# A change to a kernel

A Trainium2 kernel in raw Bass. Each change is traced through the code before it is run; then its result is given, and at the end why.

## The inputs

From the reference program:

~~~python
D_MODEL = 1024
BATCH = 1
SEQ = 1024
DEPTH = 1
DEC_BATCH = 8
DEC_SEQ = 8
PAST_LEN = 4096
PAGE_SIZE = 128
HEAD_DIM = 64
MIX_WIDTH = D_MODEL
RWKV_WIDTH = MIX_WIDTH // 2
ATTN_WIDTH = MIX_WIDTH - RWKV_WIDTH
RWKV_HEADS = RWKV_WIDTH // HEAD_DIM
ATTN_HEADS = ATTN_WIDTH // HEAD_DIM
DECAY_LORA = 32
AAA_LORA = 32
GATE_LORA = 96
RWKV_PROJ = 3 * RWKV_WIDTH + DECAY_LORA + AAA_LORA + GATE_LORA
IN_PROJ = RWKV_PROJ + 3 * ATTN_WIDTH
DILATED = ((128, 1), (512, 4), (2048, 16))
WIN_MAX = 2048
ROPE_THETA = 10000.0
N_GROUPS = 4
EXPERTS_PER_GROUP = 8
N_EXPERTS = N_GROUPS * EXPERTS_PER_GROUP
TOP_K_INNER = 2
EXPERT_FF = 256
PLE_DIM = 256
RMS_EPS = 1e-6
LNX_EPS = 1e-5 * HEAD_DIM
NEG_INF = -1e30
kernel_name = 'hymba_rwkv7_dilated_hmoe_step'
~~~

The reference program's inputs, by name, type and shape:

~~~text
x_prompt: float32 [1, 1024, 1024]
x_sample: float32 [8, 8, 1024]
cache_k_win: float32 [1, 8, 2048, 8, 64]
cache_v_win: float32 [1, 8, 2048, 8, 64]
state_wkv: float32 [1, 8, 8, 64, 64]
state_shift: float32 [1, 8, 1696]
p_prompt: float32 [1, 1, 1024, 256]
p_sample: float32 [1, 8, 8, 256]
norm_mix: float32 [1, 1024]
w_in: float32 [1, 1024, 3232]
mu_shift: float32 [1, 1696]
decay_w0: float32 [1, 512]
decay_w2: float32 [1, 32, 512]
iclr_a0: float32 [1, 512]
iclr_a2: float32 [1, 32, 512]
gate_g2: float32 [1, 96, 512]
k_k: float32 [1, 512]
k_a: float32 [1, 512]
r_k: float32 [1, 8, 64]
lnx_w: float32 [1, 512]
lnx_b: float32 [1, 512]
attn_out_norm: float32 [1, 512]
w_out: float32 [1, 1024, 1024]
norm_ffn: float32 [1, 1024]
router_group_w: float32 [1, 1024, 4]
router_group_b: float32 [1, 4]
router_expert_w: float32 [1, 1024, 32]
router_expert_b: float32 [1, 32]
expert_w_gate: float32 [1, 32, 1024, 256]
expert_w_up: float32 [1, 32, 1024, 256]
expert_w_down: float32 [1, 32, 256, 1024]
norm_ple: float32 [1, 1024]
ple_gate_w: float32 [1, 1024, 1024]
ple_proj: float32 [1, 256, 1024]
norm_final: float32 [1024]
~~~

## The kernel

This version passes the check below. Parts that the changes do not touch are left out, as marked.

~~~python
import numpy as np
import concourse.bass as bass
from concourse import mybir
from contextlib import ExitStack
D = 1024
KD = D // 128
S = 1024
NB, NT = 8, 8
TS = NB * NT
T = S + TS
CW = 64
NC = S // CW
NCH = NC + 1
H, E = 8, 64
# ... lines 15 to 52 left out
def raw_out(act, bank, n, raw, rows=128):
# ... lines 54 to 60 left out
def inputs(nc, g):
    with ExitStack() as ctx:
        sb = lambda n, s: ctx.enter_context(nc.sbuf_tensor(n, s, f32))
        sem = g.sems["inputs"].__getitem__
        bank = g.bank
# ... lines 66 to 75 left out
        with nc.Block() as block:
            @block.sync
            def _(sp):
# ... lines 79 to 93 left out
                for dst, src in g.constants:
                    sp.dma_start(dst, src).then_inc(g.s_const, 16)
# ... lines 96 to 218 left out
def rwkv(nc, g):
    with ExitStack() as ctx:
        sb = lambda n, s: ctx.enter_context(nc.sbuf_tensor(n, s, f32))
# ... lines 222 to 243 left out
        bank = g.bank
# ... lines 245 to 267 left out
        SLOTS = [("a16",), ("start",), ("bonus", 0), ("bonus", 1), ("bonus", 2), ("turn",),
                 ("gm", 0), ("gm", 0), ("bk", 0), ("v", 0), ("z16", 0), ("turned", 0),
                 ("gm", 1), ("gm", 1), ("bk", 1), ("v", 1), ("x16", 0), ("t16", 0),
                 ("gm", 2), ("gm", 2), ("bk", 2), ("v", 2), ("z16", 1), ("turned", 1),
                 ("gm", 3), ("gm", 3), ("bk", 3), ("v", 3), ("x16", 1), ("turned", 2),
# ... lines 273 to 278 left out
        both = lambda x: x.rearrange("p a t -> p (a t)")
# ... lines 280 to 283 left out
        before = lambda j: j - 1 if j >= 1 else None
        after = lambda j: j + 1 if j + 1 < J else None
# ... lines 286 to 312 left out
        with nc.Block() as block:
# ... lines 314 to 368 left out
            def _(pool):
                g.clear(pool, "attention")
            @block.tensor
            def _(pe):
# ... lines 373 to 434 left out
                def slot(j, x):
# ... lines 436 to 502 left out
                    else:
                        c0, m = turned_piece(z[1])
                        if z[0] == "wt":
                            wait_read(pe, j, at[("turned", z[1])])
                        for c in range(c0, c0 + m):
                            for hh in range(2):
                                o = (c - c0) * CW
                                if z[0] == "turned":
# ... lines 511 to 520 left out
                def between(j):
# ... lines 522 to 531 left out
                    if 0 <= j < J:
                        pe.wait_ge(s["b_xev"], PER["x"] * (j + 1))
                        pe.wait_ge(s["b_tev"], PER["t"] * (j + 1))
                        pe.wait_ge(s["v_ev"], 3 * j + 3)
# ... lines 536 to 581 left out
                def products_am(j):
                    pe.wait_ge(s["a_k"], j + 1)
                    pe.wait_ge(s["r_ev"], 3 * j + 3)
                    pe.wait_ge(s["v_ev"], 3 * j + 2)
# ... lines 586 to 667 left out
                def inverse_and_steps(j):
# ... lines 669 to 685 left out
                    if j < J:
                        pe.wait_ge(s["v_ev"], 3 * j + 3)
# ... lines 688 to 725 left out
            def _(act):
# ... lines 727 to 742 left out
                def between(j):
# ... lines 744 to 753 left out
                    def side(z):
# ... lines 755 to 770 left out
                        else:
                            c0, m = SUBS[z[1]] if z[0] == "bv" else turned_piece(z[1])
                            if z == ("turned", 0) and behind:
# ... lines 774 to 807 left out
                    if own:
                        side(("turned", 0))
# ... lines 810 to 836 left out
                    if own:
                        side(("turned", 1))
# ... lines 839 to 845 left out
                    if own:
                        side(("turned", 2))
# ... lines 848 to 1102 left out
                    last.then_inc(s["c_um"], 1)
                    dve.wait_ge(s["c_s"], (NC + 1) * (jp + 1))
                    dve.tensor_tensor(sn[:, :, :], bank[3][:, :].rearrange("p (b e) -> p b e", b=NB), s0[jp % 2][:, :, :], ALU.add)
                    dve.drain()
                    dve.tensor_tensor(sn[:, :, :], sn[:, :, :], seq_gain[:, jp % 2, :].unsqueeze(2).broadcast_to([128, NB, E]), ALU.mult).then_inc(s["d_in"], 1)
                c = PC["mu_r"]
                dve.tensor_scalar(rest[:, :], g.prm[:, c:c + 3 * J], -1.0, 1.0, ALU.mult, ALU.add)
                dve.memset(stat[:, :], 1.0)
                dve.memset(kstat[:, :], 1.0)
                dve.memset(raw_kv[:, 0:1], 0.0)
                dve.memset(raw_r[:, 0:1], 0.0).then_inc(s["ready"], 1)
                dve.drain()
                between(-1)
                for j in range(J + 1):
                    inverse_and_steps(j)
                    between(j)
SCALE = E ** -0.5
NSEL = 1280
KB = NSEL // 128
def attention(nc, g):
    with ExitStack() as ctx:
        sb = lambda n, s: ctx.enter_context(nc.sbuf_tensor(n, s, f32))
        bank = g.bank
        cos, sin = g.cos, g.sin
        count = sb("count", [128, S])
        mcache, mnew = sb("mcache", [128, NSEL]), sb("mnew", [128, TS])
        own_tok, own_half = sb("own_tok", [128, TS]), sb("own_half", [128, 2, 128])
        w3 = g.w3[:, :].rearrange("p (k i c) -> p k i c", i=3, k=KD)
        qr, kr = g.qr[:, 0:T], g.kr
        part_sin, turned = sb("part_sin", [128, 2, T]), sb("turned", [128, 2, T])
        vt = sb("vt", [128, TT, 128])
        pT = sb("pT", [128, 2, 2, 8, 128])
        eT = sb("eT", [128, KB + 1, 128])
        score = sb("score", [128, 2, 2, S])
        dscore = sb("dscore", [128, NSEL + 128])
        square = dscore[:, 0:T]
        qd, picked = sb("qd", [128, NB // 2, 2, 32]), sb("picked", [128, 2, 128])
        top, ntop = sb("top", [128, 4]), sb("ntop", [128, 4])
        total, rtotal = sb("total", [128, 16]), sb("rtotal", [128, 16])
        dtop, dntop, dtotal, drtotal = sb("dtop", [128, 4]), sb("dntop", [128, 1]), sb("dtotal", [128, 1]), sb("drtotal", [128, 1])
        kc = g.cache[:, :].rearrange("p (b n) -> p b n", b=NB)
        vc = g.cache[:, :].rearrange("p (b k c) -> p b k c", b=NB, k=KB)
# ... lines 1145 to 1151 stand in the diff
        QK = ((4, 5, 6), (7, 0, 1))
        DS = (0, 1, 3)
        hs = lambda hh: slice(64 * hh, 64 * hh + 64)
        slots = []
        for i in range(8):
            for hh in range(2):
                slots += [("turn", i, hh, b0, min(4, i + 1 - b0)) for b0 in range(0, i + 1, 4)]
            if i == 4:
                slots.append(("spread", 0))
            if i == 5:
                slots += [("dturn", n) for n in range(3)]
        slots += [("spread", 1), ("dout",)]
        NS = len(slots)
        at = {}
        for x, z in enumerate(slots):
            at.setdefault(z[:3] if z[0] == "turn" else z, []).append(x)
        uses = lambda e: len(range(e, NS, 2))
        def wait_slot_free(pe, j, x):
            if j or x >= 2:
                pe.wait_ge(free[x % 2], uses(x % 2) * j + x // 2)
        def wait_slot_read(pe, j, x):
            pe.wait_ge(free[x % 2], uses(x % 2) * j + x // 2 + 1)
# ... lines 1174 to 1184 stand in the diff
                    sp.dma_start(g.cache[:, :], g.d_vcj[j]).then_inc(s["vc_in"], 16)
                    if j + 1 < J:
                        sp.wait_ge(s["v_mm"], 4 * j + 4)
                        sp.dma_start(w3[:, :, :, :], g.d_wqkv[j + 1]).then_inc(s["q_w"], 16)
                    sp.wait_ge(s["v_ev"], 4 * j + 4)
                    sp.dma_start(g.o_v[0:S, :].rearrange("(t p) c -> p t c", p=128)[:, :, 128 * j:128 * j + 128], vt[:, 0:8, :]).then_inc(s["q_outs"], 16)
                    sp.dma_start(g.o_v[S:T, 128 * j:128 * j + 128], vt[0:64, 8, :]).then_inc(s["q_outs"], 16)
                    if j + 1 < J:
                        sp.wait_ge(s["d_valued"], j + 1)
                        sp.dma_start(g.cache[:, :], g.d_kcj[j + 1]).then_inc(s["k_in"], 16)
                sp.wait_ge(s["v_mm"], 4 * J)
                sp.dma_start(g.h[:, 0:8, :], g.d_x[0:S, :].rearrange("(t p) d -> p t d", p=128)).then_inc(g.x_in, 16)
                sp.dma_start(g.h[0:TS, 8, :], g.d_x[S:T, :]).then_inc(g.x_in, 16)
                sp.wait_ge(s["s_qk"], 8 * J)
                sp.wait_ge(s["d_scored"], J)
                sp.wait_ge(s["q_outs"], 48 * J)
                sp.wait_ge(g.rw_out, 16 * J)
                sp.dma_start(g.rwT[:, :, :], g.rw.rearrange("(j p) t -> p j t", p=128)).then_inc(g.rw_in, 16)
                sp.wait_ge(s["d_valued"], J)
                for k in range(KD):
                    sp.dma_start(g.wo[:, k, :], g.d_wout[128 * k:128 * k + 128, :]).then_inc(g.wo_in[k], 16)
                sp.wait_ge(g.c_outs, 32 * J)
                sp.wait_ge(g.out_ends, 16)
            @block.gpsimd
            def _(pool):
                pool.memset(vt[64:128, TT - 1, :], 0.0)
                pool.drain()
                pool.memset(qd[:, :, :, :], 0.0).then_inc(s["zeroed"], 1)
                g.clear(pool, "feed_forward")
            @block.tensor
            def _(pe):
                def project(j):
                    if j:
                        pe.wait_ge(s["q_w"], 16 * j)
                    else:
                        pe.wait_ge(g.qkv_in, 16)
                    for i in range(2 if j else 0):
                        for n, (a, w) in enumerate(CHUNKS):
                            if i and n:
                                pe.wait_ge(free[n - 1], uses(n - 1) * j)
                            for k in range(KD):
                                mm = pe.matmul(bank[QK[i][n]][:, 0:w], w3[:, k, i, :], g.uT[:, k, a:a + w], start=(k == 0), stop=(k == KD - 1))
                            mm.then_inc(s["q_mm"], 1)
                    if j:
                        pe.wait_ge(s["s_oev"], 2 * j)
                    value_tiles(j, 0, (0, 1, 2, 3))
                    if j == 0:
                        value_tiles(j, 2, (4, 5, 6))
                def value_tiles(j, p, tiles):
                    t0, m, b = VJ[p]
                    for t in tiles:
                        rows = min(128, T - 128 * t)
                        for k in range(KD):
                            mm = pe.matmul(bank[b][0:rows, 128 * (t - t0):128 * (t - t0) + 128],
                                           g.uT[:, k, 128 * t:128 * t + rows], w3[:, k, 2, :], start=(k == 0), stop=(k == KD - 1))
                    if t == t0 + m - 1:
                        mm.then_inc(s["v_mm"], 1)
                def decode_scores(j):
                    pe.wait_ge(s["qd_done"], j + 1)
                    pe.wait_ge(s["k_in"], 16 * (j + 1))
                    for n, (a, w) in enumerate(CUTS):
                        if n == 2 and j == 0:
                            pe.wait_ge(s["v_ev"], v_count(j, 2))
# ... lines 1248 to 1264 left out
                            mm = pe.matmul(bank[4 + 2 * hh + (b if i >= 4 else i % 2)][:, 0:w], qr[hs(hh), 128 * i:128 * i + 128],
                                           kr[hs(hh), 512 * b:512 * b + w], start=True, stop=True)
                    mm.then_inc(s["s_qk"], 1)
                def turn(j, i):
                    for hh in range(2):
                        pe.wait_ge(s["s_exp"], 16 * j + 2 * i + hh + 1)
                        for x in at["turn", i, hh]:
                            _, _, _, b0, m = slots[x]
                            wait_slot_free(pe, j, x)
                            for b in range(b0, b0 + m):
                                mm = pe.transpose(bank[x % 2][:, 128 * (b - b0):128 * (b - b0) + 128],
                                                  score[:, i % 2, hh, 128 * b:128 * b + 128], g.ident[:, :])
                            mm.then_inc(s["s_slot"], 1)
                def values(j, i):
                    for hh in range(2):
                        for x in at["turn", i, hh]:
                            wait_slot_read(pe, j, x)
                    if i in (0, 4, 7):
                        pe.wait_ge(s["v_ev"], v_count(j, {0: 1, 4: 2, 7: 3}[i]))
                    for b in range(i + 1):
                        for hh in range(2):
                            mm = pe.matmul(bank[2 + i // 4][hs(hh), 128 * (i % 4):128 * (i % 4) + 128], vt[:, b, hs(hh)], pT[:, i % 2, hh, b, :],
                                           start=(b == 0), stop=(b == i))
                    mm.then_inc(s["s_pv"], 1)
                def spread(j, half):
                    x, = at["spread", half]
                    pe.wait_ge(s["s_rt"], 8 * j + 4 * half + 4)
                    wait_slot_free(pe, j, x)
                    for q in range(4):
                        for hh in range(2):
                            u = 8 * half + 2 * q + hh
                            mm = pe.matmul(bank[x % 2][hs(hh), 128 * q:128 * q + 128], rtotal[:, u:u + 1].broadcast_to([128, E]), g.ident[:, :],
                                           start=True, stop=True)
                    mm.then_inc(s["s_slot"], 1)
                def decode_turn(j):
                    pe.wait_ge(s["d_exped"], j + 1)
                    for n, (k0, m) in enumerate(TURNS):
                        x, = at["dturn", n]
                        wait_slot_free(pe, j, x)
                        for k in range(k0, k0 + m):
                            mm = pe.transpose(bank[x % 2][:, 128 * (k - k0):128 * (k - k0) + 128], dscore[:, 128 * k:128 * k + 128], g.ident[:, :])
                        mm.then_inc(s["s_slot"], 1)
                def decode_values(j, half):
                    if half == 0:
                        pe.wait_ge(s["vc_in"], 16 * (j + 1))
                        pe.wait_ge(s["v_ev"], v_count(j, 3))
                        for n in range(3):
                            wait_slot_read(pe, j, at["dturn", n][0])
                    for k in range(KB + 1):
                        for q in range(4):
                            v = vc[:, 2 * q + half, k, :] if k < KB else vt[:, TT - 1, :]
                            mm = pe.matmul(bank[2][32 * q:32 * q + 32, 128 * half:128 * half + 128], eT[:, k, 32 * q:32 * q + 32], v,
                                           start=(k == 0), stop=(k == KB))
                    if half == 1:
                        mm.then_inc(s["d_valued"], 1)
                def decode_out(j):
                    x, = at["dout",]
                    pe.wait_ge(s["d_pick"], j + 1)
                    wait_slot_free(pe, j, x)
# ... lines 1324 to 1338 stand in the diff
                        if i == 0:
                            pe.wait_ge(s["d_read"], j + 1)
                        if i == 1 and j:
# ... lines 1342 to 1348 stand in the diff
                            decode_values(j, i - 6)
                        turn(j, i)
                        if i:
                            values(j, i - 1)
                        if i == 4:
                            spread(j, 0)
                        if i == 5:
                            decode_turn(j)
                    values(j, 7)
                    spread(j, 1)
                    decode_out(j)
            def turned_out(engine, j, x):
                kind = slots[x][0]
                engine.wait_ge(s["s_slot"], NS * j + x + 1)
                if kind == "turn":
                    _, i, hh, b0, m = slots[x]
                    if i >= 2:
                        engine.wait_ge(s["s_pv"], 8 * j + i - 1)
                    out = pT[:, i % 2, hh, b0:b0 + m, :].rearrange("p b q -> p (b q)")
                else:
                    k0, m = TURNS[slots[x][1]]
                    out = eT[:, k0:k0 + m, :].rearrange("p k q -> p (k q)")
                if x % 2:
                    engine.tensor_copy(out, bank[1][:, 0:128 * m]).then_inc(free[1], 1)
                else:
                    engine.activation(out, bank[0][:, 0:128 * m], ACT.Copy).then_inc(free[0], 1)
            @block.scalar
            def _(act):
                def heads_out(j, half):
                    act.wait_ge(s["s_pv"], 8 * j + 4 * half + 4)
                    act.activation(g.attT[:, j, 512 * half:512 * half + 512], bank[2 + half][:, :], ACT.Copy).then_inc(s["s_oev"], 1)
# ... lines 1380 to 1386 stand in the diff
                        act.wait_ge(s["v_mm"], v_count(j, p))
                        rows = min(128, T - 128 * t0)
                        act.activation(vt[0:rows, t0:t0 + m, :].rearrange("p t c -> p (t c)"), bank[b][0:rows, 0:128 * m],
                                       ACT.Copy).then_inc(s["v_ev"], 1)
# ... lines 1391 to 1396 stand in the diff
                            act.wait_ge(s["s_neg"], 16 * j + u + 1)
                            n = 128 * (i + 1)
                            act.activation(score[:, i % 2, hh, 0:n], score[:, i % 2, hh, 0:n], ACT.Exp, bias=ntop[:, u % 4:u % 4 + 1],
                                           accum_out=total[:, u:u + 1]).then_inc(s["s_exp"], 1)
                    exponents(0)
                    exponents(1)
                    values_out(1)
                    for i in range(8):
                        if i >= 2:
# ... lines 1406 to 1412 stand in the diff
                                if x % 2 == 0:
                                    turned_out(act, j, x)
                        if i == 0:
                            act.wait_ge(s["d_raised"], j + 1)
                            act.activation(dscore[:, 0:NSEL + TS], dscore[:, 0:NSEL + TS], ACT.Exp, bias=dntop[:, 0:1], accum_out=dtotal[:, 0:1]).then_inc(s["d_exped"], 1)
                        if i == 4:
                            heads_out(j, 0)
                        if i == 5:
                            for n in range(3):
                                x, = at["dturn", n]
                                if x % 2 == 0:
                                    turned_out(act, j, x)
                    heads_out(j, 1)
                    act.wait_ge(free[(NS - 1) % 2], uses((NS - 1) % 2) * (j + 1))
                    act.activation(square if j else g.sqsum[:, :], g.attT[:, j, :], ACT.Square).then_inc(s["sq_done"], 1)
            @block.vector
            def _(dve):
                def add_squares(j):
                    dve.wait_ge(s["sq_done"], j + 1)
                    dve.tensor_tensor(g.sqsum[:, :], g.sqsum[:, :], square, ALU.add)
                    dve.drain()
                def rotate(j):
                    if j == 0:
                        for i, x in enumerate((qr, kr)):
                            dve.tensor_tensor(part_sin[:, i, :], x[:, :], sin[:, :], ALU.mult).then_inc(s["q_part"], 1)
                        for i, x in enumerate((qr, kr)):
                            dve.tensor_tensor(x[:, :], x[:, :], cos[:, :], ALU.mult)
                        dve.drain()
                    for i, x in enumerate((qr, kr)):
                        for n, (a, w) in enumerate(CHUNKS if j else ()):
                            dve.wait_ge(s["q_mm"], 6 * (j - 1) + 3 * i + n + 1)
                            if i and n == 0:
                                add_turned(j, 0)
                                dve.wait_ge(s["q_outs"], 48 * j)
                            end = dve.tensor_tensor(part_sin[:, i, a:a + w], bank[QK[i][n]][:, 0:w], sin[:, a:a + w], ALU.mult)
                            dve.tensor_tensor(x[:, a:a + w], bank[QK[i][n]][:, 0:w], cos[:, a:a + w], ALU.mult)
                            if n == 2:
                                end.then_inc(s["q_part"], 1)
                        if j:
                            dve.drain()
                    if j == 0:
                        add_turned(j, 0)
                    add_turned(j, 1)
                def add_turned(j, i):
                    x = (qr, kr)[i]
                    dve.wait_ge(s[("q_turned", "k_turned")[i]], 64 * (j + 1))
# ... lines 1459 to 1464 stand in the diff
                                o = 16 * half + 8 * hh
                                last = dve.tensor_copy(qd[hs(hh), :, half, o:o + 8], tokens[:, :, half, :])
                        last.then_inc(s["qd_done"], 1)
                def decode_soften(j):
                    dve.wait_ge(s["d_scored"], j + 1)
                    parts = [(a, w, bank[DS[n]][:, 0:w], mcache[:, a:a + w]) for n, (a, w) in enumerate(CUTS)]
                    parts.append((NSEL, TS, bank[DS[2]][:, NSEL - 1024:NSEL - 1024 + TS], mnew[:, :]))
                    for n, (a, w, in0, in1) in enumerate(parts):
                        last = dve.tensor_tensor_reduce(out=dscore[:, a:a + w], in0=in0, in1=in1, scale=SCALE, scalar=-3e38,
                                                        op0=ALU.add, op1=ALU.max, accum_out=dtop[:, n:n + 1])
                        if n == 1:
                            last.then_inc(s["d_read"], 1)
                    dve.memset(dscore[:, NSEL + TS:NSEL + 128], 0.0)
                    dve.drain()
                    dve.tensor_reduce(dntop[:, :], dtop[:, :], AX.X, ALU.max)
                    dve.drain()
                    dve.tensor_scalar(dntop[:, :], dntop[:, :], -1.0, None, ALU.mult).then_inc(s["d_raised"], 1)
                def soften(j, i, heads=(0, 1)):
                    dve.wait_ge(s["s_qk"], 8 * j + i + 1)
                    n = 128 * (i + 1)
                    for hh in heads:
                        if i >= 2:
                            dve.wait_ge(s["s_slot"], NS * j + at["turn", i - 2, hh][-1] + 1)
                        u = (2 * i + hh) % 4
                        for b in range(1 + (i >= 4)):
                            w = min(512, n - 512 * b)
                            acc = top[:, 2 * hh + b:2 * hh + b + 1]
                            dve.tensor_tensor_reduce(out=score[:, i % 2, hh, 512 * b:512 * b + w], in0=bank[4 + 2 * hh + (b if i >= 4 else i % 2)][:, 0:w],
                                                     in1=count[:, S - n + 512 * b:S - n + 512 * b + w], scale=SCALE, scalar=-3e38,
                                                     op0=ALU.add, op1=ALU.max, accum_out=acc)
                        dve.drain()
                        if i >= 4:
                            dve.tensor_scalar(ntop[:, u:u + 1], top[:, 2 * hh:2 * hh + 1], top[:, 2 * hh + 1:2 * hh + 2], -1.0, ALU.max, ALU.mult).then_inc(s["s_neg"], 1)
                        else:
                            dve.tensor_scalar(ntop[:, u:u + 1], top[:, 2 * hh:2 * hh + 1], -1.0, None, ALU.mult).then_inc(s["s_neg"], 1)
                def invert(j, i):
                    dve.wait_ge(s["s_exp"], 16 * j + 2 * i + 2)
                    dve.reciprocal(rtotal[:, 2 * i:2 * i + 2], total[:, 2 * i:2 * i + 2]).then_inc(s["s_rt"], 1)
                def normalise(j, half):
                    x, = at["spread", half]
                    dve.wait_ge(s["s_oev"], 2 * j + half + 1)
                    dve.wait_ge(s["s_slot"], NS * j + x + 1)
                    cols = slice(512 * half, 512 * half + 512)
                    dve.tensor_tensor(g.attT[:, j, cols], g.attT[:, j, cols], bank[x % 2][:, :], ALU.mult).then_inc(free[x % 2], 1)
                def decode_pick(j):
                    dve.wait_ge(s["d_exped"], j + 1)
                    dve.reciprocal(drtotal[:, :], dtotal[:, :])
                    dve.drain()
# ... lines 1513 to 1529 stand in the diff
                            normalise(j, 0)
                        for hh in range(2):
                            if 1 <= i < 7:
                                soften(j, i + 1, (hh,))
                            for x in at["turn", i, hh]:
                                if x % 2:
                                    turned_out(dve, j, x)
                        invert(j, i)
                        if i == 5:
                            for n in range(3):
                                x, = at["dturn", n]
                                if x % 2:
                                    turned_out(dve, j, x)
                    decode_pick(j)
                    normalise(j, 1)
                    x, = at["dout",]
                    dve.wait_ge(s["s_slot"], NS * j + x + 1)
                    dve.tensor_copy(g.attT[:, j, S:T], bank[x % 2][:, 0:TS]).then_inc(free[x % 2], 1)
                add_squares(J - 1)
G, EPG, NE, FF = 4, 8, 32, 256
CAP = 128
PASSES = -(-T // CAP)
SLOTS = PASSES * NE * CAP
BIG = 1e30
WR = 96
NW, NX = 4, 3
CAPS = [128] * 10 + [96] * 12 + [64] * 10
BASE = [sum(CAPS[:e]) for e in range(NE)]
SINGLES, PAIRED = CAPS.index(64), list(range(CAPS.index(64), NE, 2))
TURNS = [(e,) for e in range(SINGLES - 4 * len(PAIRED))]
for n, e in enumerate(PAIRED):
    TURNS += [(len(TURNS) - n + i,) for i in range(4)] + [(e, e + 1)]
NU = len(TURNS)
IN_TURN = [e for places in TURNS for e in places]
load_of = {e: n for n, e in enumerate(IN_TURN)}
turn_of = lambda e: next(u for u, places in enumerate(TURNS) if e in places)
rows_in = lambda u: sum(CAPS[e] for e in TURNS[u])
pairs_to = lambda u: sum(len(places) == 2 for places in TURNS[:u + 1])
gathers_to = lambda u: sum(len(TURNS[n]) for n in range(u % NX, u + 1, NX))
WSIZE = 2 * KD * FF + 2 * D
def rows_of(t):
# ... lines 1571 to 1587 left out
def feed_forward(nc, g):
    with ExitStack() as ctx:
        sb = lambda n, s, d=f32: ctx.enter_context(nc.sbuf_tensor(n, s, d))
        bank = g.bank
# ... lines 1592 to 1636 left out
        with nc.Block() as block:
            @block.sync
            def _(sp):
                for dst, src in LOADS:
                    if dst is i32t:
                        sp.wait_ge(s["summed"], 1)
                    sp.dma_start(dst, src).then_inc(s["consts"], 16)
# ... lines 1644 to 1673 left out
            def _(pool):
                pool.memset(g.h[64:128, TT - 1, :], 0.0).then_inc(s["zeroed"], 1)
# ... lines 1676 to 1688 left out
            def _(pe):
# ... lines 1690 to 1715 left out
                def turn(t):
# ... lines 1717 to 1721 left out
                    mm.then_inc(s["turned"], 1)
# ... lines 1723 to 1842 left out
            def _(act):
# ... lines 1844 to 1851 left out
                def turned_out(t):
                    act.wait_ge(s["turned"], t + 1)
# ... lines 1854 to 1870 left out
                act.wait_ge(s["zeroed"], 1)
# ... lines 1872 to 1906 left out
            def _(dve):
# ... lines 1908 to 1931 left out
                def normed(t):
# ... lines 1933 to 1938 left out
                    if t >= 3:
                        dve.wait_ge(kept[t % 3], 16 * (t // 3))
                        dve.wait_ge(s["turned"], t - 2)
# ... lines 1942 to 1956 left out
                dve.wait_ge(s["zeroed"], 1)
# ... lines 1958 to 2013 left out
                def ordered():
                    op(dve.tensor_tensor(turns, pairs(i32t), chosen, ALU.mult))
                    op(dve.tensor_reduce(key, turns, AX.X, ALU.add))
                    op(dve.tensor_scalar(cap, spot, float(CAPS.count(128)), 32.0, ALU.is_lt, ALU.mult))
                    dve.tensor_copy(order[:, :], key).then_inc(s["ordered"], 1)
                    dve.drain()
                    op(dve.tensor_scalar(key, spot, float(NE - CAPS.count(64)), 32.0, ALU.is_lt, ALU.mult))
                    op(dve.scalar_tensor_tensor(out=cap, in0=key, scalar=64.0, in1=cap, op0=ALU.add, op1=ALU.add))
                    dve.tensor_scalar(key, spot, float(NE - CAPS.count(64)), 32.0, ALU.min, ALU.mult)
                    dve.tensor_scalar(counted, spot, float(CAPS.count(128)), 32.0, ALU.min, ALU.mult)
# ... lines 2024 to 2106 left out
def later_passes(nc, g):
    with ExitStack() as ctx:
        sb = lambda n, s, d=f32: ctx.enter_context(nc.sbuf_tensor(n, s, d))
        bank = g.bank
# ... lines 2111 to 2119 left out
        def one_pass(p):
# ... lines 2121 to 2141 left out
            with nc.Block() as block:
# ... lines 2143 to 2150 left out
                def _(pool):
                    pool.wait_ge(s["idx_in"], 16)
                    for e in range(NE):
                        if e:
                            pool.wait_ge(s["turned"], e)
                        pool.indirect_dma_start(xg, None, g.xn[:, :], bass.IndirectOffsetOnAxis(idx[:, e:e + 1], 0)).then_inc(s["x_in"], 16)
                @block.tensor
                def _(pe):
                    for e in range(NE):
# ... lines 2160 to 2165 left out
                        mm.then_inc(s["turned"], 1)
# ... lines 2167 to 2197 left out
                def _(dve):
                    for e in range(NE):
                        dve.wait_ge(s["turned"], e + 1)
# ... lines 2201 to 2233 left out
def finish(nc, g):
    with ExitStack() as ctx:
        sb = lambda n, s: ctx.enter_context(nc.sbuf_tensor(n, s, f32))
        sem = g.sems["finish"].__getitem__
        bank = g.bank
# ... lines 2239 to 2244 left out
        gain_in, combined, squared, meaned, rooted, normed, turned, evac, gates, sigd, updated, y_squared, y_meaned, y_rooted, y_ready, outs = (
# ... lines 2246 to 2248 left out
        with nc.Block() as block:
# ... lines 2250 to 2265 left out
            def _(dve):
# ... lines 2267 to 2273 left out
                def normalise(t):
# ... lines 2275 to 2280 left out
                    if t >= 2:
                        dve.wait_ge(turned, t - 1)
                    dve.tensor_scalar(un[:, t % 2, :], g.h[:, t, :], x, None, ALU.mult).then_inc(normed, 1)
                def turned_out(t):
                    dve.wait_ge(turned, t + 1)
# ... lines 2286 to 2314 left out
            def _(pe):
                def turn(t):
# ... lines 2317 to 2322 left out
                    mm.then_inc(turned, 1)
# ... lines 2324 to 2368 left out
CACHE_POSITIONS = [x for x in range(1536) if x % 16 < 8] + list(range(1536, 2048))
def masks():
# ... lines 2371 to 2389 left out
    count = log_count(np.arange(128)[:, None] + (S - 128) - np.arange(S)[None, :])
    r = np.arange(128)
    mcache = log_count(2048 + (r % NT)[:, None] - np.array(CACHE_POSITIONS)[None, :])
    token = NT * (r // 16) + r % NT
    own = np.arange(TS)[None, :]
    mnew = np.where(token[:, None] // NT == own // NT, log_count(token[:, None] % NT - own % NT), -8e30)
    half = (r // 16 % 2)[:, None, None] == np.arange(2)[None, :, None]
    own_half = half & ((r // NT % 2)[:, None, None] == (np.arange(128) // E)[None, None, :])
# ... lines 2398 to 2401 left out
    routing = dict(upper=f(p < q), valid=f(valid), pad_a=f(np.stack([np.where(valid, 0, SLOTS + 128 * k + np.arange(128)[:, None]) for k in range(2)], 1)), w4=f(row(np.arange(G, 0, -1))),
                   w32=f(row(np.arange(NE, 0, -1))), i32t=f(row(np.arange(NE))), tok=np.ascontiguousarray(tokens.astype(np.int32)), tokv=f(np.where(valid, tokens, 0)), iota=f(row(np.arange(128))), fixed=f(row(1e5 * np.maximum(NW - np.arange(NE), 0) - np.arange(NE))), zeros=np.zeros((SLOTS + 256, 1), np.int32))
    return dict(routing, mcache=f(mcache), mnew=f(mnew), own_tok=f(token[:, None] == own), own_half=f(own_half), cos=f(np.cos(ang)), sin=f(np.where(p % E < 32, 1, -1) * np.sin(ang)), count=f(count), m_low=f(low), m_level=f(level), m_pair=f(pair), m_seq=f(mseq), m_eye=f(two(s == t)),
                keep=f(np.broadcast_to(keep, (128, T))), ones=f(np.ones((128, 128))), headones=f(p // E == q // E), ident=f(p == q),
                center=f((p == q) - (p // E == q // E) / E), headsel=f(p // E == np.arange(2)[None, :]))
def lay_out(i):
    a = {k: np.asarray(v) for k, v in i.items()}
    x = np.concatenate([a["x_prompt"].reshape(S, D), a["x_sample"].reshape(TS, D)], 0)
    cols = np.zeros((128, PCN), np.float32)
    def put(name, v):
        k = -(-v.size // 128)
        for n in range(k):
            part = v[128 * n:128 * n + 128]
            cols[:part.size, PC[name] + n] = part
    mu = a["mu_shift"][0]
    for n, v in (("norm_mix", a["norm_mix"][0]), ("mu_r", mu[0:RW]), ("mu_k", mu[RW:2 * RW]), ("mu_v", mu[2 * RW:3 * RW]),
                 ("mu_l", mu[3 * RW:]), ("w0", a["decay_w0"][0]), ("a0", a["iclr_a0"][0]),
                 ("k_k", a["k_k"][0]), ("k_a", a["k_a"][0]), ("r_k", a["r_k"][0].reshape(-1)), ("lnx_w", a["lnx_w"][0]),
                 ("lnx_b", a["lnx_b"][0]), ("attn_norm", a["attn_out_norm"][0]), ("norm_ffn", a["norm_ffn"][0]), ("norm_ple", a["norm_ple"][0])):
        put(n, v)
    c = np.ascontiguousarray
    edges = np.pad(a["state_shift"][0].T, ((0, 128 * (3 * J + 2) - RP), (0, 0))).reshape(3 * J + 2, 128, NB).transpose(1, 0, 2)
    kcj = c(a["cache_k_win"][0].reshape(NB, 2048, J, 128)[:, CACHE_POSITIONS].transpose(2, 3, 0, 1).reshape(J, 128, NB * NSEL))
    vcj = c(a["cache_v_win"][0].reshape(NB, 2048, J, 128)[:, CACHE_POSITIONS].reshape(NB, KB, 128, J, 128).transpose(3, 2, 0, 1, 4).reshape(J, 128, NB * NSEL))
    wrkv = c(a["w_in"][0][:, :3 * RW].reshape(KD, 128, 3, J, 128).transpose(3, 2, 1, 0, 4))
    wqkv = c(a["w_in"][0][:, RP:].reshape(KD, 128, 3, J, 128).transpose(3, 1, 0, 2, 4))
    over = lambda v: c(np.broadcast_to(v, (128, v.size)))
    p = np.concatenate([a["p_prompt"][0].reshape(S, -1), a["p_sample"][0].reshape(TS, -1)], 0)
    wr = np.pad(np.concatenate([a["router_group_w"][0], a["router_expert_w"][0]], 1), ((0, 0), (0, WR - G - NE)))
    return dict(masks(), kcj=kcj, wqkv=wqkv, wrkv=wrkv, x=x, wout=c(a["w_out"][0]), ffn_gain=over(a["norm_ffn"][0]), final_gain=over(a["norm_final"]),
                wr=c(wr.reshape(KD, 128, WR).transpose(1, 0, 2)), br=over(np.concatenate([a["router_group_b"][0], a["router_expert_b"][0]])),
                weg=c(a["expert_w_gate"][0]), weu=c(a["expert_w_up"][0]), wed=c(a["expert_w_down"][0]), pgate=c(a["ple_gate_w"][0]),
                pproj=c(a["ple_proj"][0]), pT=c(p.T), vcj=vcj, xT=c(x.T), prm=cols, win=c(np.pad(a["w_in"][0], ((0, 0), (0, 128)))),
                w2a2=c(np.concatenate([a["decay_w2"][0], a["iclr_a2"][0]], 0)), g2=c(a["gate_g2"][0]),
                edges=c(edges), stT=c(a["state_wkv"][0].transpose(1, 3, 0, 2).reshape(RW, NB * E)))
OUTS = dict(ends=(128, 3 * J + 2, 1 + NB), pwkv=(RW, E), swkv=(RW, NB * E), kT=(RW, T), v=(T, RW), y=(T, D))
NAMES = dict(
    early="s_const k_mm w3_r w3_k w3_v wwa_in0 edges",
    inputs="x0 x1 x2 x3 x4 x5 squared summed meaned rooted normed w_in done evac tail tail_evac first mixed mixed_b params",
    rwkv="wwa_in1 wg_in0 wg_in1 s0_in0 s0_in1 v_mm r_mm w_mm a_mm g_mm k_ev v_ev r_ev w_ev a_ev g_ev "
                 "ends a_cum a_kk a_sq a_ss a_max a_root a_rec a_nb a_nbx a_exp a_k a_bk a_v a_rkr a_ar1 a_query "
                 "b_am b_init b_initx b_slot b_free0 b_free1 b_z b_zev b_x b_xev b_t b_tev "
# ... lines 2444 to 2450 stand in the diff
                 "p_in shifted exped counted ranked placed found idx ordered p_done p_out "
                 "x_turned xev up silu gated h_turned h down yev stored0 stored1 kept0 kept1 kept2 w0 w1 w2 w3 wd0 wd1 wd2 wd3 x0 x1 x2",
    later_passes="tok_in zero_in scat idx_in x_in turned xev up silu h down yev stored w0 w1 rows combined y0 y1",
    finish="gain_in combined squared meaned rooted normed turned evac gates sigd updated y_squared y_meaned y_rooted y_ready outs y0 y1 y2 y3")
NAMES = {stage: names.split() for stage, names in NAMES.items()}
class Parts:
    def __init__(self):
        self.sems, self.held = {}, {}
    def take(self, nc, stage):
        self.held[stage] = ExitStack()
        self.sems[stage] = {n: self.held[stage].enter_context(nc.semaphore(f"{stage}_{n}")) for n in NAMES[stage]}
    def give_back(self, *stages):
        for stage in stages:
            self.held.pop(stage).close()
    def clear(self, pool, *stages):
        for stage in stages:
            for semaphore in self.sems[stage].values():
                pool.sem_clear(semaphore)
def build(nc, g):
    with ExitStack() as ctx:
        sb = lambda n, s, d=f32: ctx.enter_context(nc.sbuf_tensor(n, s, d))
        g.bank = [ctx.enter_context(nc.psum_tensor(f"bank{i}", [128, 512], f32)) for i in range(8)]
        for stage in ("early", "kept", "inputs", "rwkv"):
            g.take(nc, stage)
        g.s_const = g.sems["early"]["s_const"]
        g.qkv_in, g.x_in, g.rw_in = (g.sems["kept"][n] for n in ("qkv_in", "mixed_in", "rw_in"))
        g.turn_in, g.c_outs, g.rw_out, g.out_ends = (g.sems["kept"][n] for n in ("turn_in", "c_outs", "rw_out", "out_ends"))
        g.wo_in, g.wp_in = ([g.sems["kept"][f"{n}{k}"] for k in range(KD)] for n in ("wo", "wp"))
        with nc.Block() as block:
            @block.gpsimd
            def _(pool):
                g.clear(pool, "early", "inputs")
        g.prm = sb("prm", [128, PCN])
        g.ones, g.ident = sb("ones", [128, 128]), sb("ident", [128, 128])
        g.table = nc.dram_tensor("table", (SLOTS + 256, 1), i32, kind="Internal").ap()
        g.xn = nc.dram_tensor("xn_rows", (TT * 128, D), f32, kind="Internal").ap()
        g.rw = nc.dram_tensor("rw_rows", (RW, T), f32, kind="Internal").ap()
        g.yb = nc.dram_tensor("y_rows", (sum(CAPS), D), f32, kind="Internal").ap()
        g.yb2 = nc.dram_tensor("y_rows_later", (NE * CAP, D), f32, kind="Internal").ap()
        g.h = sb("h", [128, TT, D])
        g.ss = sb("ss", [128, TT])
        with ExitStack() as mix:
# ... lines 2493 to 2497 left out
            with ExitStack() as early:
# ... lines 2499 to 2508 left out
                with nc.sbuf_tensor("tw", [64, T], f32) as g.tw, nc.sbuf_tensor("sg", [96, T], f32) as g.sg:
                    inputs(nc, g)
                    g.give_back("inputs")
                    g.take(nc, "attention")
# ... lines 2513 to 2521 left out
            attention(nc, g)
            g.give_back("attention")
# ... lines 2524 to 2557 left out
~~~

## The check

Each version is built for the chip and then run in the instruction-level simulator with its race detector on. The run must end, and the outputs must be finite and agree with the reference within bounds. A version can fail by a data race, a semaphore race, a deadlock, NaN or inf, wrong values, a read of memory that it has not written, or a refusal by the build. The simulator fills memory that was never written with NaN and refuses most reads of bytes that still belong to an earlier tile.

## Change 1, to the kernel above

~~~diff
--- before.py
+++ after.py
@@ -1145,7 +1145,7 @@
         s = g.sems["attention"]
         free = (s["s_free0"], s["s_free1"])
         VJ = [(0, 4, 2), (8, 1, 2), (4, 3, 3), (7, 1, 2)]
-        v_order = lambda j: (0, 1, 2, 3) if j else (0, 2, 1, 3)
+        v_order = lambda j: (0, 1, 2, 3) if j else (0, 2, 3, 1)
         v_count = lambda j, p: len(VJ) * j + v_order(j).index(p) + 1
         CUTS = [(0, 512), (512, 512), (1024, NSEL - 1024)]
         TURNS = [(0, 4), (4, 4), (8, 3)]
@@ -1174,11 +1174,17 @@
         with nc.Block() as block:
             @block.sync
             def _(sp):
-                for dst, src in ((count, g.d_count), (mcache, g.d_mcache), (mnew, g.d_mnew), (own_tok, g.d_own_tok)):
-                    sp.dma_start(dst[:, :], src).then_inc(s["tables"], 16)
-                sp.dma_start(own_half[:, :, :], g.d_own_half).then_inc(s["tables"], 16)
+                sp.dma_start(count[:, :], g.d_count).then_inc(s["count_in"], 16)
                 sp.dma_start(g.cache[:, :], g.d_kcj[0]).then_inc(s["k_in"], 16)
                 for j in range(J):
+                    for i in range(2):
+                        sp.wait_ge(s["q_part"], 2 * j + i + 1)
+                        for b in range(2, 4):
+                            sp.dma_start(turned[32 * (b ^ 1):32 * (b ^ 1) + 32, i, :], part_sin[32 * b:32 * b + 32, i, :]).then_inc(s[("q_turned", "k_turned")[i]], 16)
+                    if j == 0:
+                        for dst, src in ((mcache, g.d_mcache), (mnew, g.d_mnew), (own_tok, g.d_own_tok)):
+                            sp.dma_start(dst[:, :], src).then_inc(s["tables"], 16)
+                        sp.dma_start(own_half[:, :, :], g.d_own_half).then_inc(s["tables"], 16)
                     sp.wait_ge(s["q_done"], 2 * j + 2)
                     sp.dma_start(g.o_kT[128 * j:128 * j + 128, :], kr[:, :]).then_inc(s["q_outs"], 16)
                     sp.wait_ge(s["d_scored"], j + 1)
@@ -1324,15 +1330,19 @@
                     for half in range(2):
                         mm = pe.matmul(bank[x % 2][:, 0:TS], picked[:, half, :], own_tok[:, :], start=(half == 0), stop=(half == 1))
                     mm.then_inc(s["s_slot"], 1)
-                pe.wait_ge(s["zeroed"], 1)
                 for j in range(J):
                     project(j)
                     pe.wait_ge(s["q_done"], 2 * j + 2)
                     scores(j, 0)
                     scores(j, 1)
+                    if j == 0:
+                        value_tiles(j, 3, (7,))
+                        pe.wait_ge(s["v_ev"], v_count(j, 3))
+                        value_tiles(j, 1, (8,))
                     decode_scores(j)
-                    pe.wait_ge(s["v_ev"], 4 * j + 1)
-                    value_tiles(j, 1, (8,))
+                    if j:
+                        pe.wait_ge(s["v_ev"], v_count(j, 0))
+                        value_tiles(j, 1, (8,))
                     for i in range(8):
                         if 1 <= i < 7:
                             scores(j, i + 1)
@@ -1342,7 +1352,7 @@
                             pe.wait_ge(s["d_raised"], j + 1)
                         if 1 <= i < 4 and j:
                             value_tiles(j, 2, (3 + i,))
-                        if i == 5:
+                        if i == 5 and j:
                             pe.wait_ge(s["s_oev"], 2 * j + 1)
                             value_tiles(j, 3, (7,))
                         if i >= 6:
@@ -1380,7 +1390,7 @@
                 for j in range(J):
                     for i in range(2):
                         act.wait_ge(s["q_part"], 2 * j + i + 1)
-                        for b in range(4):
+                        for b in range(2):
                             act.dma_start(turned[32 * (b ^ 1):32 * (b ^ 1) + 32, i, :], part_sin[32 * b:32 * b + 32, i, :]).then_inc(s[("q_turned", "k_turned")[i]], 16)
                     def values_out(p):
                         t0, m, b = VJ[p]
@@ -1391,6 +1401,7 @@
                     values_out(0)
                     if j == 0:
                         values_out(2)
+                        values_out(3)
                     def exponents(i):
                         for hh in range(2):
                             u = 2 * i + hh
@@ -1406,7 +1417,7 @@
                             exponents(i)
                         if i == 3 and j:
                             values_out(2)
-                        if i == 5:
+                        if i == 5 and j:
                             values_out(3)
                         for hh in range(2):
                             for x in at["turn", i, hh]:
@@ -1459,6 +1470,8 @@
                     dve.tensor_tensor(x[:, :], x[:, :], turned[:, i, :], ALU.add).then_inc(s["q_done"], 1)
                     dve.drain()
                     if i == 0:
+                        if j == 0:
+                            dve.wait_ge(s["zeroed"], 1)
                         for hh in range(2):
                             tokens = qr[hs(hh), S:T].rearrange("p (q a t) -> p q a t", q=4, a=2)
                             for half in range(2):
@@ -1513,17 +1526,18 @@
                     dve.wait_ge(s["d_valued"], j + 1)
                     dve.scalar_tensor_tensor(out=picked[:, :, :], in0=bank[2][:, 0:256].rearrange("p (a c) -> p a c", a=2), scalar=drtotal[:, 0:1],
                                              in1=own_half[:, :, :], op0=ALU.mult, op1=ALU.mult).then_inc(s["d_pick"], 1)
-                dve.wait_ge(s["zeroed"], 1)
                 dve.wait_ge(g.turn_in, 32)
                 for j in range(J):
                     if j >= 2:
                         add_squares(j - 1)
                     rotate(j)
                     if j == 0:
-                        dve.wait_ge(s["tables"], 80)
+                        dve.wait_ge(s["count_in"], 16)
                         dve.wait_ge(g.rw_out, 16 * J)
                     soften(j, 0)
                     soften(j, 1)
+                    if j == 0:
+                        dve.wait_ge(s["tables"], 64)
                     decode_soften(j)
                     for i in range(8):
                         if i == 5:
@@ -2444,7 +2458,7 @@
                  "c_u c_uev c_uev1 c_s c_sev c_y c_yev c_last c_um "
                  "d_in d_mean d_sq d_var d_eps d_root d_rec d_bc d_bcx ready t_mm t_ev",
     kept="qkv_in mixed_in rw_in turn_in c_outs rw_out out_ends wo0 wo1 wo2 wo3 wo4 wo5 wo6 wo7 wp0 wp1 wp2 wp3 wp4 wp5 wp6 wp7",
-    attention="tables q_w q_mm q_part q_turned k_turned q_done qd_done v_mm v_ev q_outs k_in vc_in zeroed "
+    attention="count_in tables q_w q_mm q_part q_turned k_turned q_done qd_done v_mm v_ev q_outs k_in vc_in zeroed "
                  "s_qk s_neg s_exp s_rt s_slot s_free0 s_free1 s_pv s_oev sq_done "
                  "d_scored d_read d_raised d_exped d_valued d_pick",
     feed_forward="summed meaned rooted gained projected evicted added zeroed squared f_meaned f_rooted consts xnorm turned evac logits lev "
~~~

### Trace

1. Hunks in order.
 - `v_order` for j=0 becomes (0, 2, 3, 1); this changes `v_count`.
 - SP: `count` goes onto new semaphore `count_in`. The other four tables go on `tables`, issued inside the j=0 trip. SP now issues the `turned` copies for b=2,3.
 - PE: start wait on `zeroed` removed. At j=0 tile 7 (piece 3), then tile 8 (piece 1), both bank 2, come before `decode_scores`. For j≥1 the old place stays.
 - PE at i=5: the `s_oev` wait and tile 7 now only for j≥1.
 - ACT: copies for b=0,1 only; `values_out(3)` moves to the front at j=0.
 - DVE: `zeroed` wait moved into `add_turned(0, 0)`; `count_in` 16 before `soften`; `tables` 64 before `decode_soften`.
 - NAMES: `count_in` added.

2. Semaphore names and space. `count_in` is in `NAMES["attention"]`, so `take` makes it and the generic `clear` covers it. Held together: rwkv 66, kept 24, early 7, attention 31, or 128 in all, below the 256 that a core has. No tensor grows.

3. Table counts. `count` is one DMA: 16, and the wait is 16. `mcache`, `mnew`, `own_tok` and `own_half` make four: 64, and the wait is 64. `count` is read in `soften`, after `count_in`. `mcache` and `mnew` are read in `decode_soften`, after `tables`. `own_half` is read by DVE in `decode_pick`, later still. PE reads `own_tok` in `decode_out` after `d_pick`, which DVE raises after the `tables` wait. All readers are covered.

4. Do the split copies still add up? Per j and i, ACT adds 2×16 and SP adds 2×16: 64, matching `wait_ge(..., 64 * (j + 1))`. Could an increment of trip j+1 fill in for one of trip j? Those copies need `q_part` of 2(j+1)+1, raised by DVE after it passed the full 64(j+1) wait. So only a full count meets the wait. The b values 0..3 are each issued once; destinations are disjoint 32-partition blocks. DVE's drain after reading `turned` precedes the next `q_part`, so reuse is ordered.

5. Can SP stall these copies for ever? Before trip 1, SP waits `v_mm` 4, `v_ev` 4 and `d_valued` 1, all raised inside trip 0 with no need of `rotate(1)`. In `rotate(1)` DVE at i=1, n=0 calls `add_turned(1, 0)`, needing only `q_part` 3, already raised at i=0, n=2. It then waits `q_outs` 48, issued by SP in trip 0 before its `q_part` wait. No cycle here. Middle and last trips have the same shape.

6. Is the removed `zeroed` wait replaced? Pool clears `vt[64:128, TT-1]`, drains, then clears `qd` and increments. DVE waits on it at j=0 before the first copy into `qd`. PE's first read of `qd` follows `qd_done` 1, raised after that wait; its read of `vt[:, 8, :]` in `decode_values` is later still. ACT writes rows 0:64 of tile 8, disjoint from Pool's rows. Both buffers are ordered through DVE.

7. New counts at j=0: `v_count(0,0)`=1, `(0,2)`=2, `(0,3)`=3, `(0,1)`=4. PE raises `v_mm` for pieces 0, 2, 3, 1; ACT calls `values_out` 0, 2, 3 and then 1 after the two `exponents`. Orders agree. PE waits `v_ev` 3 before tile 8; ACT needs `v_mm` 3, raised by tile 7. ACT's `exponents` need `s_neg` from `soften`, fed by the scores already issued. So no deadlock. `values(0,0)` waits `v_ev` 4, covering tile 8 and the bank 2 evacuation. At i=7 a wait of 3 covers tile 7. For j≥1 the counts are unchanged, and `v_count(j,0)`=4j+1 equals the old constant.

8. The j=0 removal at i=5 dropped `s_oev` 1. Does `decode_values(0, 0)` then write bank 2 while `heads_out(0, 0)` reads it? `decode_values` first calls `wait_slot_read` on three consecutive `dturn` slots, so one at least is even. ACT reads the even ones with an increment at i=5, after `heads_out` at i=4, on a FIFO queue. In addition `normalise(0, 0)` waits `s_oev` 1 before its own `free` increment, which comes earlier in the slot sequence. This closes.

9. Tile 7's new place at j=0: who still reads bank 2? `project(0)` calls `value_tiles(0, 0, (0, 1, 2, 3))`, filling columns 0:512 of bank 2, `v_mm`=1. ACT evacuates with `act.activation(vt[0:rows, t0:t0 + m, :]..., bank[b][0:rows, 0:128 * m], ...)`, b=2, columns 0:512, then `v_ev`=1. PE then fills bank 3 (`v_mm`=2), waits `q_done` 2, runs `scores(0,0)`, `scores(0,1)` and `value_tiles(0, 3, (7,))`. With t0=7 and b=2 this writes `bank[2][0:128, 0:128]`, all four quadrants.

10. What orders that write after ACT's read? `value_tiles` has no wait. The next wait, `v_ev` ≥ 3, stands after tile 7. `q_done` 2 comes from DVE, which waited for `q_part`-driven copies. ACT issues its copies before `values_out(0)`, so their completion says nothing about the evacuation. SP's and Pool's chains do not include ACT's activation either. The old j=0 path was covered twice: by `v_ev` ≥ `v_count(0,2)`=2 inside `decode_scores` and by `v_ev` ≥ 1. Both now lie after tile 7, or in the j≥1 branch.

11. Could `scores` supply it? Its head lies in the left-out lines. The visible body writes banks 4 to 7 and reads `qr` and `kr`; none of these depends on `v_ev`, and no printed line shows such a wait. The Trainium skill's PSUM page says TensorE writing a bank and quadrant that ScalarE reads at the same time is a collision, not arbitrated, and must be guarded by a semaphore. Timing probably lets ACT finish first, since `q_done` takes a DMA round trip, but nothing orders it; an overwrite would also spoil V tile 0.

12. Remaining place: tile 8 after `v_ev` 3 is safe, since ACT's pieces 0 and 3 of bank 2 are then both out. `decode_scores` on bank 3 still waits `v_ev` 2.

13. Weighing: counts, copies, tables and zeroing all close. The open access is PE's tile 7 write into bank 2 at j=0 against ACT's read for `values_out(0)`. The race detector should report it irrespective of timing. The residual chance of a pass rests on an unseen wait in `scores`. The forecast is a data race on PSUM bank 2.

Verdict before the run: it fails with a data race (chance of passing: 12 in 100).

### Result

The version failed with a data race.

~~~text
PsumBankConflict: PSUM bank conflict (core 0): PE WRITE(bank2) and the earlier Activation READ(bank2) both use PSUM bank 2, partitions 0-31, and nothing orders them: the earlier instruction is Activation instruction #390 and engine PE is only synchronized with Activation instructions through #385.
Prior Instruction I-9785 : ACT Activation wait:S[attention_v_mm]>=1 out=[dt.float32@vt_set:[[1152, 128], [1, 512]]] in=[dt.float32@bank2_set:[[512, 128], [1, 512]], 0, 1, 0] func=ActivationFunctionType.Copy  update:S[attention_v_ev]++1
Current Instruction I-7748 :  PE Matmult out=[dt.float32@bank2_set:[[512, 128], [1, 128]]] in=[dt.float32@w3_set+256:[[3072, 128], [1, 128]], dt.float32@h_set+896:[[9216, 128], [1, 128]]] start_tensor_calc=True stop_tensor_calc=False tile_size=(128, 128) tile_position=(0, 0) 
~~~

## Trying a fix

Steps 9 and 10 found it: PE's unguarded tile 7 matmul (I-7748) writes bank 2 while `values_out(0)`, Activation #390 (I-9785), may still read it. PE knows Activation only through #385. A repair must wait for that evacuation, `v_count(0, 0)` = 1, directly before tile 7.

~~~diff
--- before.py
+++ after.py
@@ -1337,4 +1337,5 @@
                     scores(j, 1)
                     if j == 0:
+                        pe.wait_ge(s["v_ev"], v_count(j, 0))
                         value_tiles(j, 3, (7,))
                         pe.wait_ge(s["v_ev"], v_count(j, 3))
~~~

The first `v_ev` increment completes with the bank 2 read, so the wait orders tile 7 after it. ACT needs only `v_mm` 1, raised in `project(0)`, so no deadlock follows. ACT's second increment may precede the wait, but it follows the counted one and is safe. Tile 8 and bank 3 keep their waits of 3 and 2. A second fault hidden by the first remains possible, but the other counts close, so a pass is likely. Chance of passing: 92 in 100.

The patched version passed the check.

The pass confirms that the added wait orders tile 7 behind the evacuation; the patched version was not run on a chip. It cures the fault. All of the change stays, and the patch gives up only the freedom of tile 7 to start while ACT still reads. The forecast's "ACT needs only `v_mm` 1" is false: ACT first waits for `q_part` 1 and 2, which DVE raises without tile 7.

## Why change 1 failed

Two engines that use one PSUM bank and quadrant must be ordered by a semaphore: the message reports its breach, and the Trainium skill's PSUM page states it. Before the change, PE reused bank 2 in trip 0 only after the `v_ev` wait in `decode_scores` and the one before tile 8. The change put tile 7 in front of both. On a chip an overlap raises an unarbitrated collision and can corrupt the read. Since the DMA round trip probably hides it, harm is possible rather than certain (not run).

The trace in hindsight. The forecast of the trace was right, and steps 9 and 10 decided it.

Step 2 is false: "kept 24" and "128 in all". `kept` lists 7 names plus 8 `wo` and 8 `wp`, or 23; with 66, 7 and 31 the sum is 127, still below 256.

Step 11 left a doubt over the left-out head of `scores`. The failing run settles it: nothing there ordered PE behind the read. The trace named no second fault, and the patched version passed with none showing.

To carry over. When a matmul group that reuses a PSUM bank is moved ahead of other work, check that a wait for the previous contents' evacuation still precedes its first write, not only the next tile's.
